# Reordered column-sum matmuls for the RMS statistics and a finer split of the last output pieces in the final norm

A Trainium2 kernel in Tile, reviewed for correctness before it was run.

## The reference

~~~python
import math
import jax, jax.numpy as jnp
from jax import lax
import numpy as np
D_MODEL = 1024
BATCH = 1
SEQ = 1024
DEPTH = 1
DA_HEADS = 4
DA_HEAD_DIM = 64
DA_Q_BLOCK = 128
SW_HEADS = 8
SW_KV_HEADS = 2
SW_HEAD_DIM = 64
SW_WINDOW = 128
D_FF = 2816
CONV_WIDTH = 3
EPS = 1e-6
NEG_INF = -1e30
N_BRANCHES = 2
DA_QK_WIDTH = DA_HEADS * 2 * DA_HEAD_DIM
DA_V_WIDTH = DA_HEADS * 2 * DA_HEAD_DIM
SW_Q_WIDTH = SW_HEADS * SW_HEAD_DIM
SW_KV_WIDTH = SW_KV_HEADS * SW_HEAD_DIM
IN_SPLITS = (DA_QK_WIDTH, DA_QK_WIDTH, DA_V_WIDTH, SW_Q_WIDTH, SW_KV_WIDTH, SW_KV_WIDTH, D_MODEL, D_MODEL)
IN_COLS = 3 * DA_QK_WIDTH + SW_Q_WIDTH + 2 * SW_KV_WIDTH + N_BRANCHES * D_MODEL
kernel_name = "hybrid_diffattn_swa_sinks_convffn"
def rmsnorm(x, w):
    xf = x.astype(jnp.float32)
    y = xf * lax.rsqrt(jnp.mean(xf * xf, axis=-1, keepdims=True) + EPS)
    return (y * w.astype(jnp.float32)).astype(x.dtype)
def alibi_slopes(n_heads):
    h = jnp.arange(1, n_heads + 1, dtype=jnp.float32)
    return jnp.exp2(-8.0 * h / n_heads)
def split_cols(proj):
    idx = []
    acc = 0
    for w in IN_SPLITS[:-1]:
        acc += w
        idx.append(acc)
    return jnp.split(proj, idx, axis=-1)
def diff_attention(q, k, v, lam, lam_init, subln_w):
    B, S, _ = q.shape
    H, d = DA_HEADS, DA_HEAD_DIM
    nb = S // DA_Q_BLOCK
    q = q.reshape(B, S, H, 2, d)
    k = k.reshape(B, S, H, 2, d)
    v = v.reshape(B, S, H, 2 * d)
    slopes = alibi_slopes(H)
    qb = jnp.moveaxis(q.reshape(B, nb, DA_Q_BLOCK, H, 2, d), 1, 0)
    key_pos = jnp.arange(S)
    scale = d ** -0.5
    def block(args):
        q_blk, i = args
        s = jnp.einsum('bqhcd,bshcd->bhcqs', q_blk, k, preferred_element_type=jnp.float32) * scale
        q_pos = i * DA_Q_BLOCK + jnp.arange(DA_Q_BLOCK)
        dist = q_pos[:, None] - key_pos[None, :]
        logits = s - slopes[:, None, None, None] * dist.astype(jnp.float32)
        logits = jnp.where(dist >= 0, logits, NEG_INF)
        p = jax.nn.softmax(logits, axis=-1)
        a = p[:, :, 0] - lam * p[:, :, 1]
        return jnp.einsum('bhqs,bshe->bqhe', a.astype(v.dtype), v)
    o = lax.map(block, (qb, jnp.arange(nb)))
    o = jnp.moveaxis(o, 0, 1).reshape(B, S, H, 2 * d)
    o = rmsnorm(o, subln_w) * (1.0 - lam_init)
    return o.reshape(B, S, H * 2 * d)
def sliding_window_attention(q, k, v, sinks):
    B, S, _ = q.shape
    W, KVH, d = SW_WINDOW, SW_KV_HEADS, SW_HEAD_DIM
    G = SW_HEADS // KVH
    nb = S // W
    qb = q.reshape(B, nb, W, KVH, G, d)
    def windows(t):
        tb = t.reshape(B, nb, W, KVH, d)
        tpad = jnp.concatenate([jnp.zeros_like(tb[:, :1]), tb], axis=1)
        return jnp.concatenate([tpad[:, :-1], tpad[:, 1:]], axis=2)
    kw, vw = windows(k), windows(v)
    s = jnp.einsum('bnqkgd,bnskd->bnkgqs', qb, kw, preferred_element_type=jnp.float32) * (d ** -0.5)
    q_loc = jnp.arange(W) + W
    k_loc = jnp.arange(2 * W)
    dist = q_loc[:, None] - k_loc[None, :]
    key_abs = jnp.arange(nb)[:, None] * W + k_loc[None, :] - W
    valid = ((dist >= 0) & (dist < W))[None, :, :] & (key_abs >= 0)[:, None, :]
    slopes = alibi_slopes(SW_HEADS).reshape(KVH, G)
    logits = s - slopes[:, :, None, None] * dist.astype(jnp.float32)
    logits = jnp.where(valid[None, :, None, None], logits, NEG_INF)
    sink = jnp.broadcast_to(sinks.astype(jnp.float32).reshape(KVH, G, 1, 1), logits.shape[:-1] + (1,))
    p = jax.nn.softmax(jnp.concatenate([logits, sink], axis=-1), axis=-1)[..., :-1]
    o = jnp.einsum('bnkgqs,bnskd->bnqkgd', p.astype(v.dtype), vw)
    return o.reshape(B, S, KVH * G * d)
def conv_ffn(xn, w_up, conv_w, conv_b, w_down):
    S = xn.shape[1]
    u = xn @ w_up
    upad = jnp.pad(u, ((0, 0), (CONV_WIDTH - 1, 0), (0, 0)))
    c = conv_b
    for j in range(CONV_WIDTH):
        c = c + upad[:, j:j + S] * conv_w[j]
    gate, val = jnp.split(c, 2, axis=-1)
    return (jax.nn.silu(gate) * val) @ w_down
def setup_inputs(seed: int = 0) -> dict:
    key = jax.random.key(seed)
    ks = jax.random.split(key, 18)
    f32 = jnp.float32
    nrm = lambda k, shape, s: jax.random.normal(k, shape, f32) * s
    return {
        "x": nrm(ks[0], (BATCH, SEQ, D_MODEL), 1.0),
        "norm_mix_w": 1.0 + nrm(ks[1], (DEPTH, D_MODEL), 0.02),
        "w_in": nrm(ks[2], (DEPTH, D_MODEL, IN_COLS), D_MODEL ** -0.5),
        "lambda_q1": nrm(ks[3], (DEPTH, DA_HEAD_DIM), 0.1),
        "lambda_k1": nrm(ks[4], (DEPTH, DA_HEAD_DIM), 0.1),
        "lambda_q2": nrm(ks[5], (DEPTH, DA_HEAD_DIM), 0.1),
        "lambda_k2": nrm(ks[6], (DEPTH, DA_HEAD_DIM), 0.1),
        "subln_w": 1.0 + nrm(ks[7], (DEPTH, 2 * DA_HEAD_DIM), 0.02),
        "sinks": nrm(ks[8], (DEPTH, SW_HEADS), 0.5),
        "w_br_da": nrm(ks[9], (DEPTH, DA_V_WIDTH, D_MODEL), DA_V_WIDTH ** -0.5),
        "w_br_sw": nrm(ks[10], (DEPTH, SW_Q_WIDTH, D_MODEL), SW_Q_WIDTH ** -0.5),
        "w_mix_out": nrm(ks[11], (DEPTH, D_MODEL, D_MODEL), D_MODEL ** -0.5),
        "norm_ffn_w": 1.0 + nrm(ks[12], (DEPTH, D_MODEL), 0.02),
        "w_up": nrm(ks[13], (DEPTH, D_MODEL, 2 * D_FF), D_MODEL ** -0.5),
        "conv_w": nrm(ks[14], (DEPTH, CONV_WIDTH, 2 * D_FF), CONV_WIDTH ** -0.5),
        "conv_b": nrm(ks[15], (DEPTH, 2 * D_FF), 0.02),
        "w_down": nrm(ks[16], (DEPTH, D_FF, D_MODEL), D_FF ** -0.5),
        "norm_final_w": 1.0 + nrm(ks[17], (D_MODEL,), 0.02),
    }
def reference(x, norm_mix_w, w_in, lambda_q1, lambda_k1, lambda_q2, lambda_k2, subln_w, sinks,
              w_br_da, w_br_sw, w_mix_out, norm_ffn_w, w_up, conv_w, conv_b, w_down, norm_final_w):
    for l in range(DEPTH):
        lam_init = 0.8 - 0.6 * math.exp(-0.3 * l)
        xn = rmsnorm(x, norm_mix_w[l])
        proj = xn @ w_in[l]
        da_q, da_k, da_v, sw_q, sw_k, sw_v, g_da, g_sw = split_cols(proj)
        lam = (jnp.exp(jnp.sum(lambda_q1[l].astype(jnp.float32) * lambda_k1[l].astype(jnp.float32)))
               - jnp.exp(jnp.sum(lambda_q2[l].astype(jnp.float32) * lambda_k2[l].astype(jnp.float32)))
               + lam_init)
        y_da = diff_attention(da_q, da_k, da_v, lam, lam_init, subln_w[l])
        y_sw = sliding_window_attention(sw_q, sw_k, sw_v, sinks[l])
        merged = jax.nn.sigmoid(g_da) * (y_da @ w_br_da[l]) + jax.nn.sigmoid(g_sw) * (y_sw @ w_br_sw[l])
        x = x + merged @ w_mix_out[l]
        xn = rmsnorm(x, norm_ffn_w[l])
        x = x + conv_ffn(xn, w_up[l], conv_w[l], conv_b[l], w_down[l])
    return rmsnorm(x, norm_final_w)
_drawn_inputs = setup_inputs
def setup_inputs(seed=0):
    import zlib
    import numpy as np
    out = dict(_drawn_inputs(seed))
    spreads = {}
    factors = {'norm_mix_w': 3.219,
     'lambda_q1': 4.548,
     'lambda_k1': 3.298,
     'lambda_q2': 64.0,
     'subln_w': 6.116,
     'sinks': 32.133,
     'norm_ffn_w': 4.194,
     'conv_b': 4.136,
     'norm_final_w': 8.241}
    for name, (base, spread) in spreads.items():
        noise = np.random.default_rng([zlib.crc32(name.encode()), seed]).standard_normal(out[name].shape)
        drawn = base * np.exp(spread * noise) if base else spread * noise
        out[name] = __import__('jax').numpy.asarray(drawn.astype(out[name].dtype))
    for name, factor in factors.items():
        out[name] = (out[name] * factor).astype(out[name].dtype)
    return out
~~~

## The kernel before

This version passed the check below.

Parts that the change does not touch are left out, as marked.

~~~python
import math
from contextlib import ExitStack, nullcontext
import numpy as np
import concourse.bass as bass
import concourse.tile as tile
from concourse import mybir
from concourse.masks import make_identity
F32 = mybir.dt.float32
F32R = mybir.dt.float32r
AF = mybir.ActivationFunctionType
ALU = mybir.AluOpType
PSUM = bass.MemoryType.PSUM
DRAM = bass.MemoryType.DRAM
P = 128
D = 1024
T = 1024
KC = D // P
NB = T // P
H2 = 512
DFF = 2816
NF = DFF // P
EPS = 1e-6
RAW = 3
HP, HPB, HR = 19, 9, 9
STORE = (1,9)
DEFER = (4,8)
N1 = 6
LPAD, RPAD = 480, 480
LAM_INIT = 0.2
HALVES = ((2,), (0, 0, 0, 0, 1, 1, 0, 0), (0, 0, 0, 0, 1, 0, 1, 1), (0, 0, 0, 0, 1, 0, 1, 1), (0, 0, 0, 1, 1, 0, 1, 0),
          (1, 0, 1, 1, 0, 1, 0, 0), (1, 0, 1, 1, 0, 1, 1, 0), (4,))
NEGMASK = 1e30
C_NM, C_NF, C_NO, C_CB, C_CW, C_SUB, C_QS, C_SINK, C_LAM = 0, 8, 16, 24, 68, 200, 201, 205, 213
NVEC = C_LAM + 256
class Trunk:
# ... lines 36 to 47 left out
    def tl(self, pool, shape, tag, dt=F32, **kw):
        return pool.tile(shape, dt, tag=tag, name=self.name(tag), **kw)
# ... lines 50 to 52 left out
    def ahead(self, n):
        while len(self.wq) < n and self.wsrc and (self.wsrc[0][1] != "pair" or self.uw):
            src, nk, *eng = self.wsrc.pop(0)
            if nk == "sums":
# ... lines 57 to 60 left out
            elif nk == "pair":
                first, skip = eng or (False, 0)
                self.wq.append(self.split_pair(*self.sum_pair(src, first), skip))
            else:
                self.wq.append(self.load_w(src, nk, *eng))
        if self.deep and self.wsrc and len(self.wsrc[0]) == 2 and not isinstance(self.wsrc[0][1], str):
            src, nk = self.wsrc[0]
            self.wsrc[0] = src, nk, None, None, self.load_raw(src, nk)
    def sum_pair(self, src, first=False, idle=None):
        nc = self.nc
        g = self.tl(self.wp, [P, 2, 4, P], "raw", bufs=RAW)
        nc.sync.dma_start(g.rearrange("p a k c -> p (a k) c"), src[0])
        v = self.tl(self.wp, [P, 2, 4, P], "raw", bufs=RAW) if first and not idle else self.tl(self.uw, [P, 2, 4, P], idle or "rv", bufs=2)
        nc.sync.dma_start(v.rearrange("p a k c -> p (a k) c"), src[1])
        sa, sb = (self.tl(self.sfp[0], [P, 2, 4, P], self.sfp[1]) for _ in range(2))
        tt = nc.gpsimd.tensor_tensor
        tt(sa[:, 0], v[:, 0], v[:, 1], ALU.add)
        tt(sa[:, 1], sa[:, 0], g[:, 0], ALU.subtract)
        tt(sb[:, 0], g[:, 0], v[:, 0], ALU.subtract)
        tt(sb[:, 1], g[:, 1], sa[:, 1], ALU.subtract)
        return g, v, sa, sb
    def split_pair(self, g, v, sa, sb, skip=0, end=4):
        nc = self.nc
        ops = {}
        for pool, h, l, src, names in ((self.wp, "wh", "wl", g, ("A11", "A12")), (self.uw, "sh", "sl", sa, ("S1", "S2")),
                                       (self.uw, "sh", "sl", sb, ("S3", "S4")), (self.wp, "wh", "wl", v[:, 1:2], ("A22",)))[skip:end]:
            n = len(names)
            hi = self.tl(pool, [P, n, 4, P], h, F32R)
            nc.scalar.copy(hi, src)
            lo = self.tl(pool, [P, n, 4, P], l, F32R)
            nc.vector.tensor_tensor(lo, src, hi.bitcast(F32), ALU.subtract)
            for i, name in enumerate(names):
                ops[name] = hi[:, i], lo[:, i]
        return ops
    def load_raw(self, src, nk):
        raw = self.tl(self.wp, [P, nk, P], "raw", bufs=RAW)
        self.nc.sync.dma_start(raw.rearrange("p (m k) c -> p m k c", m=src.shape[1]) if len(src.shape) == 4 else raw, src)
        return raw
    def load_w(self, src, nk=KC, eng=None, pool=None, raw=None):
        nc = self.nc
        if raw is None:
            raw = self.load_raw(src, nk)
        pool, h, l = pool or (self.wp, "wh", "wl")
        wh = self.tl(pool, [P, nk, P], h, F32R)
        self.hi = nc.scalar.copy(wh, raw)
        wl = self.tl(pool, [P, nk, P], l, F32R)
        self.lo = (eng or nc.vector).tensor_tensor(wl, raw, wh.bitcast(F32), ALU.subtract)
        return wh, wl
    def mm3_both(self, ps, w, act, kcs=range(KC), late=(), o=0):
        kcs = list(kcs)
        early = [k for k in kcs if k not in late]
        for ks in (early, list(late)):
            for hf in range(2):
                if ks:
                    self.mm3(ps[:, hf * H2:(hf + 1) * H2], w, act, hf, ks, ks[0] == kcs[0], ks[-1] == kcs[-1], o)
    def mm3(self, ps, w, act, half, kcs=range(KC), first=True, last=True, o=0):
        nc = self.nc
        wh, wl = w
        kcs = list(kcs)
        for n, kc in enumerate(kcs):
            ah, al = act(kc, half)
            nc.tensor.matmul(ps, wh[:, kc + o, :], ah, start=first and n == 0, stop=False)
            nc.tensor.matmul(ps, wh[:, kc + o, :], al, start=False, stop=False)
            nc.tensor.matmul(ps, wl[:, kc + o, :], ah, start=False, stop=last and n == len(kcs) - 1)
    def col_sums(self, ps, sqs, n, c0):
        for b in range(n):
            for k, sq in enumerate(sqs):
                self.nc.tensor.matmul(ps[:, c0 + b:c0 + b + 1], sq[:, b * P:(b + 1) * P], self.ones,
                                      start=k == 0, stop=k == len(sqs) - 1)
    def rstd_cols(self, ssq_ps, n, width):
        nc = self.nc
        ms = self.tl(self.st, [P, 8], "ms")
        nc.vector.tensor_scalar(ms[:, :n], ssq_ps[:, :n], 1.0 / width, EPS, ALU.mult, ALU.add)
        rs = self.tl(self.st, [P, 8], "rs", bufs=2)
        self.pow = nc.gpsimd.tensor_tensor(rs[:, :n], ms[:, :n], self.mhalf[:, :n], ALU.pow)
        return rs
    def spread(self, ps, rs, b0, n=4):
        for b in range(n):
            self.nc.tensor.transpose(ps[:, b * P:(b + 1) * P], rs[:, b0 + b:b0 + b + 1].to_broadcast([P, P]), self.ident)
    def run(self):
        nc, tc = self.nc, self.tc
        with ExitStack() as ctx:
            for side, n in (("left", LPAD), ("right", RPAD)):
                pad = ctx.enter_context(tc.tile_pool(name=f"pad_{side}", bufs=1, side=side))
                pad.tile([P, n // 4], F32, name=f"pad_{side}_t")
            self.cp = ctx.enter_context(tc.tile_pool(name="cp", bufs=1))
            self.st = ctx.enter_context(tc.tile_pool(name="st", bufs=4))
            self.dp = ctx.enter_context(tc.tile_pool(name="dp", bufs=1, space=DRAM))
            self.ident = self.cp.tile([P, P], F32, name="ident")
            make_identity(nc, self.ident)
            self.ones = self.cp.tile([P, 1], F32, name="ones")
            nc.gpsimd.memset(self.ones, 1.0)
            self.mhalf = self.cp.tile([P, 8], F32, name="mhalf")
            nc.gpsimd.memset(self.mhalf, -0.5)
            self.vecs = self.cp.tile([P, NVEC], F32, name="vecs")
            warm = self.cp.tile([P, 1], F32, name="warm")
            nc.scalar.activation(warm, self.ones, AF.Exp)
            nc.scalar.dma_start(self.vecs, self.vecs_d)
            self.rstd = self.cp.tile([P, T], F32, name="rstd")
            self.gd = self.dp.tile([16, P, T], F32, name="gd")
            self.x2d = self.dp.tile([8, P, T], F32, name="x2d")
            self.hd = self.dp.tile([NF, P, T], F32, name="hd")
            self.yd = self.dp.tile([8, P, T], F32, name="yd")
            self.wp = ctx.enter_context(tc.tile_pool(name="wp", bufs=2))
            self.qd = self.dp.tile([18, 2, P, T], F32, name="qd")
            self.xctx = ExitStack()
            self.xp = self.xctx.enter_context(tc.tile_pool(name="xp", bufs=1, side="right", reuse_waits="tile"))
            self.plan()
            self.project()
            self.pctx = ExitStack()
            self.psS = self.pctx.enter_context(tc.tile_pool(name="psS", bufs=2, space=PSUM, reuse_waits="tile"))
            self.psG = self.pctx.enter_context(tc.tile_pool(name="psG", bufs=2, space=PSUM, reuse_waits="tile"))
            self.psT = self.pctx.enter_context(tc.tile_pool(name="psT", bufs=2, space=PSUM, reuse_waits="tile"))
            gctx = ExitStack()
            self.gpool = gctx.enter_context(tc.tile_pool(name="gp", bufs=2, reuse_waits="tile"))
            self.attention()
            self.rest(gctx)
    def plan(self):
        self.kind = {m: "q" if m < 4 or 12 <= m < 16 else "k" if m < 8 or m == 16 else "v" if m < 18 else "g" for m in range(34)}
        self.plain = [0, 4, 8, 18, 20]
        self.pairs = [(1, 5), (9, 2), (6, 10), (3, 7), (11, 12), (13, 16), (17, 14), (15, 19)]
        gates = list(range(21, 34))
        self.back = []
        todo = [(m, hf) for m in gates for hf in range(2)]
        for steps in HALVES:
            self.back.append([[todo.pop(0) for _ in range(n)] for n in steps])
        assert not todo
        src = [(self.w_in[m], KC) for m in self.plain]
        src += [((self.w_in[a], self.w_in[b]), "pair") for a, b in self.pairs]
        src += [(self.w_in[m], KC) for m in gates]
        src += [(self.w_br[m], KC) for m in range(KC)]
        self.mix_order = [m for k in range(4) for m in (k, k + 4)]
        src += [(self.w_mix[m], KC) for m in self.mix_order]
        src += [((self.w_up[j], self.w_up[j + NF]), "pair") for j in range(NF)]
# ... lines 195 to 197 left out
        pairs = [(self.w_dn[m, :, N1:N1 + 8, :], self.w_dn[m + 4, :, N1:N1 + 8, :]) for m in range(4)]
        src.insert(len(src) - 2, (pairs[0], "sums"))
        src += [(self.w_dn[m, :, N1:N1 + 8, :], 8) for m in range(4)]
        src += [(pairs[0], "rest")] + [(p, "pair", True, 1) for p in pairs[1:]]
        src += [(self.w_dn[m, :, N1 + 8:, :], n2) for _ in range(2) for m in range(KC)]
        self.wsrc, self.wq, self.deep = src, [], False
    def project(self):
        nc, tc = self.nc, self.tc
        self.xh = [self.xp.tile([P, T], F32R, name=f"xh{k}") for k in range(KC)]
        self.xl = [self.xp.tile([P, T], F32R, name=f"xl{k}") for k in range(KC)]
        self.xact = lambda kc, hf: (self.xh[kc][:, hf * H2:(hf + 1) * H2], self.xl[kc][:, hf * H2:(hf + 1) * H2])
        with ExitStack() as ctx:
            e = ctx.enter_context
            psA = self.psT = e(tc.tile_pool(name="psA", bufs=8, space=PSUM, reuse_waits="tile"))
            tx = e(tc.tile_pool(name="tx", bufs=1, side="right", reuse_waits="tile"))
            self.uw = e(tc.tile_pool(name="uwa", bufs=2, reuse_waits="tile"))
            self.sfp = e(tc.tile_pool(name="sfa", bufs=2, reuse_waits="tile")), "sf"
            ts = [[[tx.tile([P, T], F32R, name=f"t{n}{p}{k}") for p in "hl"] for n in ("13", "42")] for k in range(4)]
            acc = self.rstd
            rows = [k + 4 * i for k in range(4) for i in range(2)]
            xr, ws = {}, []
# ... lines 219 to 235 left out
            def parts(k):
                for n, r in enumerate((k, k + 4)):
                    self.split(*ts[k][n], xr[r])
            with tc.tile_pool(name="xrp", bufs=6, reuse_waits="tile") as xrp:
                def load(kc, cuts=((0, T),)):
                    x = xr[kc] = self.tl(xrp, [P, T], "xr")
                    for a, b in cuts:
# ... lines 243 to 246 left out
                        nc.vector.scalar_tensor_tensor(self.xl[kc][:, a:b], x[:, a:b], wcol(kc), self.xh[kc][:, a:b].bitcast(F32), ALU.mult, ALU.subtract)
                    for n in range(len(ws)):
                        blocks(n, [kc])
                def square(kc):
                    x = xr[kc]
                    if kc == rows[0]:
                        nc.scalar.activation(acc, x, AF.Square)
                    else:
                        sq = self.tl(self.sfp[0], [P, T], "sf")
                        nc.scalar.activation(sq, x, AF.Square)
                        nc.vector.tensor_tensor(acc, acc, sq, ALU.add)
                    nc.scalar.mul(x, x, wcol(kc))
                wcol = lambda kc: self.vecs[:, C_NM + kc:C_NM + kc + 1]
                for i, kc in enumerate(rows[:6]):
                    load(kc, ((0, H2), (H2, T)) if i == 0 else ((0, T),))
                    if i in (1, 3):
                        ws.append(self.load_w(*self.wsrc.pop(0), pool=(self.uw, "sh", "sl") if i == 3 else None))
                        blocks(len(ws) - 1, rows[:i + 1])
                for kc in rows[:2]:
                    square(kc)
# ... lines 267 to 271 left out
                ssq = bank()
                self.col_sums(ssq, [acc], NB, 0)
                rs = self.rstd_cols(ssq, 8, D)
                wg = self.next_w()
# ... lines 276 to 300 left out
            tp = e(tc.tile_pool(name="tpa", bufs=1, reuse_waits="tile"))
            for m in self.plain[3:]:
                for hf, p in enumerate(pg):
                    g = self.tl(tp, [P, H2], ("u3", "u4")[hf])
                    nc.scalar.copy(g, p)
# ... lines 306 to 311 left out
            prods = (("P1", "A11", "B11"), ("P2", "A12", "B21"), ("P5", "S1", "T1"), ("P7", "S3", "T3"), ("P3", "S4", "B22"),
                     ("P6", "S2", "T2"), ("P4", "A22", "T4"))
            for j, ms in enumerate(self.pairs):
                w = self.next_w()
                pp = {}
# ... lines 317 to 321 left out
                for m, u in zip(ms, us):
                    if self.kind[m] == "g":
                        nc.sync.dma_start(self.gd[m - 18], u)
                    else:
                        nc.gpsimd.tensor_tensor(u, u, self.rstd, ALU.mult)
                        self.keep(m, u, (tp, "hi"))
        self.uw = None
# ... lines 329 to 356 left out
    def attention(self):
        nc, tc = self.nc, self.tc
        with ExitStack() as ctx:
            e = ctx.enter_context
            self.ap = e(tc.tile_pool(name="ap", bufs=1, side="right", reuse_waits="tile"))
            self.fpool = e(tc.tile_pool(name="fyp", bufs=1, side="right", reuse_waits="tile"))
            ap = self.ap
            lt = self.tl(self.gpool, [P, 64], "g", bufs=2)
            ls = self.st.tile([P, 4], F32, name="ls")
# ... lines 366 to 370 left out
            self.neglam = self.cp.tile([P, 1], F32, name="neglam")
            nc.vector.tensor_tensor(self.neglam, ls[:, 3:4], ls[:, 2:3], ALU.subtract)
            nc.vector.tensor_scalar(self.neglam, self.neglam, LAM_INIT, None, ALU.subtract)
            self.nsink = self.cp.tile([P, 8], F32, name="nsink")
            nc.vector.tensor_scalar(self.nsink, self.vecs[:, C_SINK:C_SINK + 8], -1.0, None, ALU.mult)
            self.subw = self.cp.tile([P, 1], F32, name="subw")
            nc.vector.tensor_scalar(self.subw, self.vecs[:, C_SUB:C_SUB + 1], 1.0 - LAM_INIT, None, ALU.mult)
            self.bias = ap.tile([P, T + 256], F32, name="bias")
# ... lines 379 to 414 left out
    def flush(self, keep):
        while len(self.stores) > keep:
            self.nc.scalar.dma_start(*self.stores.pop(0))
    def back_half(self, m, hf):
# ... lines 419 to 425 left out
    def q_stacks(self, u):
        r = []
        for m in ((u,), (12, 13), (14, 15))[max(u - 3, 0)]:
            for c in range(2):
                a, b = slice(c * 64, c * 64 + 64), slice(64 - c * 64, 128 - c * 64)
                s = self.tl(self.ap, [P, T], "u", F32R, bufs=11)
                for part, to in enumerate((a, b)):
                    self.nc.sync.dma_start(s[to].bitcast(F32), self.qd[m, part, a])
                r.append(s)
# ... lines 435 to 461 left out
    def da_at(self, r):
# ... lines 463 to 466 left out
        for part in range(2):
            j = 2 * r + 1
            self.nc.gpsimd.memset(t[j // 4, part][:, j % 4, 0:P].bitcast(F32), 0.0)
        return t
    def da_step(self, h, i, st, aT):
# ... lines 472 to 478 left out
        for c in range(2):
# ... lines 480 to 484 left out
            L = self.tl(ap, [P, T], "L", bufs=4)
# ... lines 486 to 513 left out
    def da_norm(self, h, y):
        nc, ap = self.nc, self.ap
        sqs, s0 = [], self.s0
        for hf in range(2):
            sqs.append(self.tl(ap, [P, H2], "sq", bufs=1))
            nc.scalar.activation(sqs[hf], y[:, hf * H2:(hf + 1) * H2], AF.Square)
            if hf == 0:
                ssq = self.tl(self.psT, [P, H2], "t")
                self.col_sums(ssq, sqs, 4, 0)
        box = []
        def sums():
            self.col_sums(ssq, sqs[1:], 4, 4)
            r0, t = (self.tl(self.st, [P, NB], "ms") for _ in range(2))
            nc.vector.reciprocal(r0, s0)
            nc.vector.tensor_tensor(t, r0, r0, ALU.mult)
            nc.vector.tensor_tensor(t, t, ssq[:, :NB], ALU.mult)
            rs = self.rstd_cols(t, 8, P)
            nc.gpsimd.tensor_tensor(rs, rs, r0, ALU.mult)
            box.append(rs)
        def half(hf):
# ... lines 534 to 540 left out
    def sw_v(self, v32):
        nc = self.nc
        self.vsw = [self.tl(self.ap, [P, 4, 2, 2, 64], "v", F32R, bufs=3) for _ in range(2)]
        for n, t in enumerate(self.vsw):
            ps = self.tl(self.psT, [P, 4, 2, 64], "t")
            for b in range(4):
# ... lines 547 to 550 left out
    def sw_step(self, g, n, st):
# ... lines 552 to 558 left out
        L = self.tl(ap, [P, 4, 256], "L", bufs=4)
# ... lines 560 to 578 left out
        for b in range(nblk):
# ... lines 580 to 586 left out
            parts.append((hi, lo))
        for b, (hi, lo) in enumerate(parts):
            kb = k0 // P + b
            va = self.vsw[kb // 4][:, kb % 4, g]
            for m, pt in enumerate((hi, lo)):
                nc.tensor.matmul(po, va, pt, start=b == 0 and m == 0, stop=b == nblk - 1 and m == 1)
        t = self.tl(self.gpool, [P, 4, P], "g", bufs=2)[0:64]
# ... lines 594 to 600 left out
    def rest(self, gctx):
        nc, tc = self.nc, self.tc
        with ExitStack() as ctx:
# ... lines 604 to 606 left out
            with gctx, ExitStack() as bctx:
                yrp = bctx.enter_context(tc.tile_pool(name="yrp", bufs=4, reuse_waits="tile"))
                yp = bctx.enter_context(tc.tile_pool(name="yp", bufs=1, reuse_waits="tile"))
                bp = bctx.enter_context(tc.tile_pool(name="bp", bufs=2, reuse_waits="tile"))
                parts = []
                for c in range(8):
# ... lines 613 to 615 left out
                    parts.append(self.split(*(yp.tile([P, T], F32R, name=f"y{p}{c}") for p in "hl"), r))
# ... lines 617 to 620 left out
                mp = mctx.enter_context(tc.tile_pool(name="mp", bufs=1, side="right", reuse_waits="tile"))
                for m in range(KC):
                    w = self.next_w()
                    gs = []
                    for br in range(2):
                        g = self.tl(bp, [P, T], "gr", bufs=4)
                        nc.sync.dma_start(g, self.gd[8 * br + m])
                        i = nc.gpsimd.tensor_tensor(g, g, self.rstd, ALU.mult)
                        if m == 0:
                            tc.add_manual_dep(i.ins, self.last.ins.name, mybir.DependencyInfo(mybir.DependencyClass.Sync, mybir.DependencyReason.DATA),
# ... lines 631 to 637 left out
                    for hf in range(2):
# ... lines 639 to 641 left out
                        nc.vector.tensor_tensor(g, g, ps, ALU.mult)
                    (nc.vector if m == KC - 1 else nc.gpsimd).tensor_tensor(gs[0], gs[0], gs[1], ALU.add)
                    a = mp.tile([P, T], F32R, name=f"mh{m}")
                    b = mp.tile([P, T], F32R, name=f"ml{m}")
# ... lines 646 to 656 left out
    def mix(self, mh, ml, mctx):
        nc, tc = self.nc, self.tc
        self.fctx = ExitStack()
        self.cpl = self.fctx.enter_context(tc.tile_pool(name="cpl", bufs=2, reuse_waits="tile"))
        self.xctx2 = ExitStack()
        xc = self.xctx2.enter_context(tc.tile_pool(name="xc", bufs=1, reuse_waits="tile"))
        self.B = {}
        xt = {(n, k, p): xc.tile([P, w], F32R, name=f"{n}_{k}{p}") for n, w in (("B11", H2), ("B21", H2), ("T13", T), ("B22", H2)) for k in range(4) for p in "hl"}
        self.sfp = self.xctx2.enter_context(tc.tile_pool(name="sfp", bufs=2, reuse_waits="tile")), "sf"
        self.t42 = [self.tl(self.cpl, [P, T], "c") for _ in range(2)] + [self.tl(self.sfp[0], [P, T], "t42", bufs=1)]
        acc = self.rstd
        mact = lambda kc, hf: (mh[kc][:, hf * H2:(hf + 1) * H2], ml[kc][:, hf * H2:(hf + 1) * H2])
        self.tctx = ExitStack()
        xtp = self.tctx.enter_context(tc.tile_pool(name="xtp", bufs=2, reuse_waits="tile"))
        xw = {}
        for i, m in enumerate(self.mix_order):
            x2 = self.tl(xtp, [P, T], "x2")
            nc.sync.dma_start(x2, self.xT[m])
# ... lines 675 to 682 left out
            if i == 0:
                nc.scalar.activation(acc, x2, AF.Square)
            if i == 6:
                pair = self.sum_pair(self.wsrc.pop(0)[0], True)
            if i % 2:
                self.operands(xt, xtp, xw, i // 2)
            for hf in range(2 if i else 0):
                sq = self.tl(xtp, [P, H2], "t", bufs=3)
                nc.scalar.activation(sq, x2[:, hf * H2:(hf + 1) * H2], AF.Square)
                nc.gpsimd.tensor_tensor(acc[:, hf * H2:(hf + 1) * H2], acc[:, hf * H2:(hf + 1) * H2], sq, ALU.add)
        self.flush(0)
        mctx.close()
# ... lines 695 to 716 left out
    def product(self, ps, a, b, ks=range(4), first=True, last=True, skip=False):
        nc = self.nc
        ks = list(ks)
        ah, al = a
        for n, k in enumerate(ks):
            bh, bl = self.B[b, k]
            nc.tensor.matmul(ps, ah[:, k, :], bh, start=first and n == 0, stop=False, skip_group_check=skip)
            nc.tensor.matmul(ps, ah[:, k, :], bl, start=False, stop=False, skip_group_check=skip)
            nc.tensor.matmul(ps, al[:, k, :], bh, start=False, stop=last and n == len(ks) - 1, skip_group_check=skip)
    def hidden(self, pair):
        nc, tc = self.nc, self.tc
        with ExitStack() as ctx:
            e = ctx.enter_context
            psF = e(tc.tile_pool(name="psF", bufs=8, space=PSUM, reuse_waits="tile"))
            self.psT = psF
            xc2 = e(tc.tile_pool(name="xc2", bufs=1, side="right", reuse_waits="tile"))
            self.uw = e(tc.tile_pool(name="uw", bufs=3, side="right", reuse_waits="tile"))
# ... lines 734 to 738 left out
            for j in range(NF):
                w, ps = ready.pop(j) if j else (w0, {})
                if j == 0:
# ... lines 742 to 744 left out
                    for k in range(4):
                        hi, lo = self.split(*(xc2.tile([P, T], F32R, name=f"T42_{k}{p}") for p in "hl"), self.t42[k])
                        self.B["T4", k], self.B["T2", k] = ((hi[:, c], lo[:, c]) for c in (slice(0, H2), slice(H2, T)))
                    self.tctx.close()
                    tp = e(tc.tile_pool(name="tp", bufs=2, side="right", reuse_waits="tile"))
                    ssq = self.tl(psF, [P, H2], "t")
                    for n, (name, a, b) in enumerate(prods[:5]):
                        self.product(ps[name], w[a], b, (3,), first=False)
                        if n == 4:
# ... lines 754 to 756 left out
                if j == NF - 1:
                    with tc.high_priority(50):
                        for k, r in enumerate(raw):
                            for hf in range(2):
                                h = self.tl(self.uw, [P, 2, H2], ("sh", "sl", "rv", "rv", "sh", "sl")[2 * k + hf], F32R, **({"bufs": 2} if k == 1 else {}))
# ... lines 762 to 777 left out
                if j < NF - 1:
                    w, ps = ready[j + 1] = self.next_w(), {}
                    if j == NF - 2:
                        raw = [self.tl(self.sfp[0], [P, T], "t42", bufs=1)] + [self.tl(self.sfp[0], [P, T], "sf") for _ in range(2)]
                        for k, r in enumerate(raw):
                            nc.sync.dma_start(r, self.hd[k])
                    for name, a, b in prods[:2 if j == 0 else 0]:
# ... lines 785 to 797 left out
    def open_down(self):
        tc = self.tc
        self.dctx = ExitStack()
        self.hrp = self.dctx.enter_context(tc.tile_pool(name="hrp", bufs=HR, reuse_waits="tile"))
        self.hp = self.dctx.enter_context(tc.tile_pool(name="hp", bufs=HP, reuse_waits="tile"))
# ... lines 803 to 834 left out
    def conv(self, m, us, tp, after=None):
        nc = self.nc
        nc.gpsimd.memset(us[:, 0:2], 0.0)
        i = (nc.vector if m % NF == 0 else nc.gpsimd).tensor_tensor(us[:, 2:], us[:, 2:], self.rstd, ALU.mult)
        if after is not None:
            self.tc.add_manual_dep(i.ins, after.ins.name, mybir.DependencyInfo(mybir.DependencyClass.Sync, mybir.DependencyReason.DATA), reason="later")
# ... lines 841 to 846 left out
    def down(self):
        nc, tc = self.nc, self.tc
        with ExitStack() as ctx:
            e = ctx.enter_context
            psD = self.psD = e(tc.tile_pool(name="psD", bufs=4, space=PSUM, reuse_waits="tile"))
            xp = e(tc.tile_pool(name="x3p", bufs=1, side="right", reuse_waits="tile"))
            self.uw = e(tc.tile_pool(name="uwd", bufs=2, side="right", reuse_waits="tile"))
            self.hpb = e(tc.tile_pool(name="hpb", bufs=HPB, side="right", reuse_waits="tile"))
            self.sfp = self.cpl, "c"
            self.B = {}
            tt = nc.vector.tensor_tensor
            bank = lambda n: self.tl(psD, [P, H2], "dy"[n])
            x3 = xp.tile([P, KC, T], F32, name="x3")
            col = lambda m, hf: x3[:, m, hf * H2:(hf + 1) * H2]
            def mms(ps, w, hf, js, a=0, b=H2, each=None):
                for n, j in enumerate(js):
                    h, l = (t[:, a:b] for t in self.hs[hf, j])
                    for i, (v, x) in enumerate(((w[0], h), (w[0], l), (w[1], h))):
                        nc.tensor.matmul(ps, v[:, n, :], x, start=n == i == 0, stop=n == len(js) - 1 and i == 2)
                    if each:
                        each(n)
# ... lines 868 to 873 left out
            n = N1 // 2
            for i, (m, c) in enumerate(self.pieces):
                if i % 2 == 0:
                    with tc.high_priority(150 if i < 4 else 0):
# ... lines 878 to 880 left out
                for hf in range(2):
                    if c == 0:
                        pss[m, hf] = bank(hf)
                    js = range(n * c, n * c + n)
                    for q, j in enumerate(js):
                        h, l = self.hs[hf, j]
                        for p, (v, x) in enumerate(((w[0], h), (w[0], l), (w[1], h))):
                            nc.tensor.matmul(pss[m, hf], v[:, q, :], x, start=c == q == p == 0, stop=c == 1 and q == n - 1 and p == 2 and (m > 3 or hf > 0))
                if i in (2, 8):
                    ms = slice(4 - i // 8 * 4, 8 - i // 8 * 4)
                    nc.sync.dma_start(x3[:, ms], self.x2d[ms].rearrange("m p t -> p m t"))
                for _ in range(n if i < 2 else 1):
                    if preps:
# ... lines 894 to 896 left out
                if i in STORE:
                    with tc.issue_after(self.load.ins):
                        self.late.pop(0)()
                if i == len(self.pieces) - 1:
                    sums.pop(0)()
                if c == 1:
                    for hf in range(m < 4, 2):
                        x = col(m, hf)
                        tt(x, x, pss[m, hf], ALU.add)
            assert not preps
            ys = []
            for m in range(4):
                wh, wl = self.next_w()
                y, ps = bank(1), pss[m, 0]
                ys.append(y)
                self.product(y, (wh[:, 0:4], wl[:, 0:4]), "B11", skip=True)
                self.product(ps, (wh[:, 4:8], wl[:, 4:8]), "B21", first=False)
                for p in (y, ps):
                    tt(col(m, 0), col(m, 0), p, ALU.add)
                if sums:
                    sums.pop(0)()
            late = [(hf, j) for hf in range(2) for j in range(N1 + 8, NF)]
            for m, y in enumerate(ys):
                w = self.next_w()
                ps = bank(0)
                self.product(ps, w["S1"], "T1")
                for x in (col(m, 1), col(m + 4, 1)):
                    tt(x, x, ps, ALU.add)
                self.product(y, w["S2"], "T2", first=False, skip=True)
                tt(col(m, 1), col(m, 1), y, ALU.add)
                ps = bank(0)
                self.product(ps, w["S4"], "B22")
                tt(col(m, 1), col(m, 1), ps, ALU.add)
                self.product(y, w["S3"], "T3", first=False, skip=True)
                for hf in range(2):
                    tt(col(m + 4, hf), col(m + 4, hf), y, ALU.add)
                ps = bank(0)
                self.product(ps, w["A22"], "T4")
                tt(col(m + 4, 0), col(m + 4, 0), ps, ALU.subtract)
                for _ in range(4):
                    hf, j = late.pop(0)
                    self.load_h(j, hf)
            acc = self.tl(self.uw, [P, 2, H2], "sh")
            js = range(N1 + 8, NF)
            q = H2 // 2
            def evac(ps, m, hf, a=0, b=H2):
                x = x3[:, m, hf * H2 + a:hf * H2 + b]
                tt(x, x, ps, ALU.add)
                sum_ = acc[:, hf, a:b]
                sq = sum_ if m == 0 else self.tl(self.uw, [P, b - a], "sl")
                nc.scalar.activation(sq, x, AF.Square)
                if m and (m < KC - 1 or not hf):
                    tt(sum_, sum_, sq, ALU.add)
                nc.scalar.mul(x, x, self.vecs[:, C_NO + m:C_NO + m + 1])
                return sq
            tail = []
            for hf in range(2):
                for m in range(KC if hf == 0 else KC - 2):
                    w = self.next_w()
                    ps = bank(m % 2)
                    mms(ps, w, hf, js)
                    evac(ps, m, hf)
                    for _ in range(1 if m < 4 else len(tail)):
                        if tail:
                            tail.pop(0)()
                if hf == 0:
                    tail = self.last_norm(psD, [acc[:, 0]], x3, 0, 0, H2, ((0, 2, nc.vector), (6, 8, nc.gpsimd), (2, 4, nc.vector), (4, 6, nc.vector)))
            ws = [(m, self.next_w()) for m in (KC - 2, KC - 1)]
            for a, b in ((0, q), (q, H2)):
                for m, w in ws:
                    ps = bank(m % 2)[:, :q]
                    mms(ps, w, 1, js, a, b, lambda n, m=m: tail.pop(0)() if a and n == (4 if m < KC - 1 else 2) else None)
                    sq = evac(ps, m, 1, a, b)
                tail = self.last_norm(psD, [acc[:, 1, a:b], sq], x3, H2, a, b, ((0, 1, nc.vector), (1, 3, nc.vector), (6, 8, nc.gpsimd), (3, 6, nc.vector)) if a else
                                      ((0, 3, nc.gpsimd), (3, 5, nc.vector), (5, 8, nc.vector)))
            for f in tail:
                f()
        self.dctx.close()
        self.fctx.close()
    def last_norm(self, psD, sqs, x3, t0, a, b, pieces):
        nc = self.nc
        n, box = (b - a) // P, []
        def sums():
            ssq = self.tl(psD, [P, H2], "d")
            self.col_sums(ssq, sqs, n, 0)
            box.append(self.rstd_cols(ssq, n, D))
        def spread():
            ps = self.tl(psD, [P, H2], "d")
            self.spread(ps, box[0], 0, n)
            ps2 = self.tl(psD, [P, H2], "y")
            self.spread(ps2, box[0], 0, n)
            rs = self.rstd[:, t0 + a:t0 + b]
            nc.scalar.copy(rs, ps2[:, :b - a])
            box.extend((ps, rs))
        def scale(i):
            ps, rs = box[1:]
            for m0, m1, eng in pieces[i:i + 1]:
                x = x3[:, m0:m1, t0 + a:t0 + b]
                r = rs if eng is nc.gpsimd else ps[:, :b - a]
                eng.tensor_tensor(x, x, r.unsqueeze(1).to_broadcast([P, m1 - m0, b - a]), ALU.mult)
                (nc.scalar if i % 2 else nc.sync).dma_start(
                    self.out[m0:m1, :, t0 + a:t0 + b].rearrange("m p t -> p m t"), x)
        def rest():
            spread()
            for i in range(len(pieces)):
                scale(i)
        return [sums, rest] if b - a < H2 else [sums, spread] + [lambda i=i: scale(i) for i in range(len(pieces))]
def _chunks(w):
    k, n = w.shape
    return np.ascontiguousarray(w.reshape(k // P, P, n // P, P).transpose(2, 1, 0, 3))
def _cols(v):
    return np.ascontiguousarray(v.reshape(-1, P).T)
def _bias():
    p = np.arange(P, dtype=np.float32)[:, None]
    d = 896 + p - np.arange(T, dtype=np.float32)[None, :]
    da = np.where(d >= 0, d, np.float32(NEGMASK))
    d = 128 + p - np.arange(256, dtype=np.float32)[None, :]
    sw = np.where((d >= 0) & (d < 128), d, np.float32(NEGMASK))
    return np.concatenate([da, sw], 1).astype(np.float32)
def kernel(x, norm_mix_w, w_in, lambda_q1, lambda_k1, lambda_q2, lambda_k2, subln_w, sinks,
           w_br_da, w_br_sw, w_mix_out, norm_ffn_w, w_up, conv_w, conv_b, w_down, norm_final_w):
    import concourse.bacc as _bacc
    from concourse.bass_utils import run_bass_kernel_spmd as _run
    a = lambda t: np.asarray(t)
    rep = lambda v: np.broadcast_to(a(v).reshape(1, -1), (P, a(v).size))
    qs = np.empty((P, 4), np.float32)
    for h in range(8):
        qs[64 * (h % 2):64 * (h % 2) + 64, h // 2] = -0.125 * 2.0 ** (h + 1)
    cw = a(conv_w)[0].reshape(3, 2 * NF, P).transpose(2, 1, 0).reshape(P, -1)
    vecs = np.concatenate(
        [_cols(a(norm_mix_w)[0]), _cols(a(norm_ffn_w)[0]), _cols(a(norm_final_w)), _cols(a(conv_b)[0]), cw,
         a(subln_w)[0].reshape(P, 1), qs, rep(sinks), rep(lambda_q1), rep(lambda_k1), rep(lambda_q2), rep(lambda_k2)], 1)
    ins = {
        "xT": np.ascontiguousarray(a(x)[0].T).reshape(KC, P, T),
        "w_in": _chunks(a(w_in)[0]),
        "w_br": _chunks(np.concatenate([a(w_br_da)[0], a(w_br_sw)[0]], 0)),
        "w_mix": _chunks(a(w_mix_out)[0]),
        "w_up": _chunks(a(w_up)[0]),
        "w_down": _chunks(a(w_down)[0]),
# ... lines 1036 to 1040 left out
    for name, v in ins.items():
        arrays[f"in_{name}"] = v
        args.append(nc.dram_tensor(f"in_{name}", v.shape, mybir.dt.from_np(v.dtype), kind="ExternalInput").ap())
    out = nc.dram_tensor("out_T", (KC, P, T), F32, kind="ExternalOutput").ap()
# ... lines 1045 to 1050 left out
~~~

## The change

The end of the kernel waits on the sum of squares of the final RMSNorm, which adds an accumulated tile `acc` and the last chunk's own `sq`. Walking the operands in the outer loop of `col_sums` lets TensorE finish all column sums of `acc` before `sq` is ready, so only the short second pass remains on the critical path. `skip_group_check` is set for calls with several operands because their column groups now interleave. The last vector piece of the closing scale is also cut from three chunks to two plus one, so that the final store is smaller.

~~~diff
--- before.py
+++ after.py
@@ -122,12 +122,12 @@
             nc.tensor.matmul(ps, wh[:, kc + o, :], ah, start=first and n == 0, stop=False)
             nc.tensor.matmul(ps, wh[:, kc + o, :], al, start=False, stop=False)
             nc.tensor.matmul(ps, wl[:, kc + o, :], ah, start=False, stop=last and n == len(kcs) - 1)
     def col_sums(self, ps, sqs, n, c0):
-        for b in range(n):
-            for k, sq in enumerate(sqs):
+        for k, sq in enumerate(sqs):
+            for b in range(n):
                 self.nc.tensor.matmul(ps[:, c0 + b:c0 + b + 1], sq[:, b * P:(b + 1) * P], self.ones,
-                                      start=k == 0, stop=k == len(sqs) - 1)
+                                      start=k == 0, stop=k == len(sqs) - 1, skip_group_check=len(sqs) > 1)
     def rstd_cols(self, ssq_ps, n, width):
         nc = self.nc
         ms = self.tl(self.st, [P, 8], "ms")
         nc.vector.tensor_scalar(ms[:, :n], ssq_ps[:, :n], 1.0 / width, EPS, ALU.mult, ALU.add)
@@ -966,9 +966,9 @@
                 for m, w in ws:
                     ps = bank(m % 2)[:, :q]
                     mms(ps, w, 1, js, a, b, lambda n, m=m: tail.pop(0)() if a and n == (4 if m < KC - 1 else 2) else None)
                     sq = evac(ps, m, 1, a, b)
-                tail = self.last_norm(psD, [acc[:, 1, a:b], sq], x3, H2, a, b, ((0, 1, nc.vector), (1, 3, nc.vector), (6, 8, nc.gpsimd), (3, 6, nc.vector)) if a else
+                tail = self.last_norm(psD, [acc[:, 1, a:b], sq], x3, H2, a, b, ((0, 1, nc.vector), (1, 3, nc.vector), (6, 8, nc.gpsimd), (3, 5, nc.vector), (5, 6, nc.vector)) if a else
                                       ((0, 3, nc.gpsimd), (3, 5, nc.vector), (5, 8, nc.vector)))
             for f in tail:
                 f()
         self.dctx.close()
~~~

## The check

The check is the build for the chip, then a run in the instruction-level simulator with its race detector on. The run must end, and the outputs must be finite and agree with the reference within bounds. The ways it can end:

A. it passes
B. a data race: two accesses to the same memory (SBUF, PSUM or DRAM) that nothing orders, a PSUM bank conflict among them
C. a semaphore race: a wait that different increments can meet, or an increment or clear that is not ordered with a wait and can change what the wait sees
D. deadlock or hang: instructions wait on each other for ever, whether the build finds the cycle, the simulator stops, or the run times out
E. NaN or inf turns up in an output or on the way
F. wrong values: finite, but they differ from the reference by more than the check allows
G. a read of memory that was never written or still holds another tile's data, or an access out of bounds
H. the build refuses the kernel: no space, an operand or instruction that the hardware rules do not allow, or a check of the builder such as low-precision accumulation
I. the chip stops the program with an error

## The review, before the run

**Accumulation in `col_sums` (highest risk).** The output of step (k, b) is one fp32 column, `ps[:, c0 + b:c0 + b + 1]`, on all 128 partitions. All columns of a call lie in one PSUM bank. The flag is `start=k == 0`.

The Trainium skill's PSUM page says a starting matmul clears the written bits of the whole 2 KiB bank on every quadrant it writes, not only those of its own column. A later non-starting matmul adds where the bit is set and overwrites where it is clear.

The old order finished column b, both operands, before column b+1 started, so a clear could only hit finished columns. The new order opens every column before any second operand arrives.

Callers visible in the listing:
- `self.col_sums(ssq, [acc], NB, 0)` has one operand, so order is irrelevant.
- `da_norm` calls with `sqs` while it holds one tile, then with `sqs[1:]`, again one tile. Safe.
- `last_norm` for the first half passes `[acc[:, 0]]`. Safe.
- `last_norm(psD, [acc[:, 1, a:b], sq], ...)` passes two operands, with `n = (b - a) // P` = 256/128 = 2.

Trace of the two-operand call:
1. k=0, b=0, start: column 0 = sum of `acc`, bit 0 set.
2. k=0, b=1, start: clears the bank's bits, including bit 0. Column 1 = sum of `acc`, bit 1 set.
3. k=1, b=0, no start: bit 0 is clear, so column 0 is overwritten with the sum of `sq` alone.
4. k=1, b=1, no start: bit 1 is set, so column 1 is correct.

In `evac` the last chunk for `hf` = 1 is not added into `acc` (`if m and (m < KC - 1 or not hf)`). So `acc` holds chunks 0 to 6 and `sq` holds chunk 7. Column 0 therefore keeps 128 of 1024 squares, while `rstd_cols(ssq, n, D)` still divides by 1024.

The mean square is about one eighth of the true one, and rstd is about sqrt(8) = 2.8 times too large. The call runs for a=0 and a=256, so tokens 512–639 and 768–895 come out about 2.8 times too big. That is 256 of 1024 tokens, all finite.

**The group check.** `skip_group_check=len(sqs) > 1` turns off the group check exactly where groups interleave. It does not change the start flags or the bits. The use in `product(y, ..., skip=True)` is different: there one group in bank `y` is read and later resumed, and no other start hits that bank meanwhile.

**Reads of uninitialised PSUM.** Both columns are written before `ssq_ps[:, :n]` is read, so no NaN arises. The value stays positive and EPS is added, so the power of -0.5 is finite.

**Ordering and races.** All matmuls into `ssq` are on TensorE in program order, and Tile orders the vector read after them. The bank is a fresh "d" tile. `sq` and `acc` slices are tracked tiles. No semaphore is written by hand.

**PSUM slots.** `psD` has four slots each for "d" and "y", eight banks in all. The change allocates nothing new.

**Piece split.** `(0,1), (1,3), (6,8), (3,5), (5,6)` covers chunks 0 to 7 once each. `rest` loops over `len(pieces)`, so the fifth piece runs. Queue parity sends it through `nc.sync`. The broadcast shape follows `m1 - m0`, and the GpSimd piece still reads `rs` from SBUF. This part is sound.

**Tail closures.** The a=0 call returns `[sums, rest]`, and the two chunk loops of the second quarter pop one each. The last list is drained by `for f in tail`. The counts are unchanged.

**Least trusted place:** the loop order in `col_sums` with `start=k == 0` and two columns in one bank. It passes only if a start clears no more than its own column, which contradicts the documented zero region.

Chances: A 5%, B 1%, C 0.5%, D 1%, E 1%, F 88%, G 1%, H 2%, I 0.5%.

Forecast: F.

## The result

The version gave wrong values.

~~~text
output 0 (1, 1024, 1024): relative error 9.222e-01 (under 2e-2 is asked for); farthest at (0, 624, 785): 111.75794982910156 for 31.82875633239746
~~~

## Why

**The fault.** `col_sums` now walks operands in the outer loop and columns in the inner one, and still passes `start=k == 0`. Every column of a call is one fp32 column of the same PSUM bank. The Trainium skill's PSUM page says a starting matmul clears the written bits, not the data, of the whole 2 KiB bank on the quadrants it writes. A non-starting matmul then adds where the bit is set and overwrites where it is clear.

Of the calls printed, only one has two operands and more than one column: `self.last_norm(psD, [acc[:, 1, a:b], sq], x3, H2, a, b, ...)`. There `n, box = (b - a) // P, []` gives n = 256 / 128 = 2. The order is:

1. k=0, b=0, start: column 0 takes the sum of `acc`, and its bit is set.
2. k=0, b=1, start: the whole bank's bits are cleared, column 0's among them. Column 1 takes its sum of `acc`.
3. k=1, b=0, no start: column 0's bit is clear, so the sum of `sq` replaces the sum of `acc`.
4. k=1, b=1, no start: column 1's bit is set, so it adds correctly.

For the second half, `if m and (m < KC - 1 or not hf)` leaves chunk 7 out of `acc`, so column 0 keeps only chunk 7's 128 squares. `rstd_cols(ssq, n, D)` still divides by 1024. The scale comes out about sqrt(8) = 2.83 times too large in the first 128 tokens of each 256-token piece, that is 512–639 and 768–895.

**The message.** The farthest element is token 624, inside 512–639. Its ratio is 111.758 / 31.829 = 3.51. That means chunk 7 held about 1/12.3 of that token's squares instead of the average 1/8, a plausible extreme. If the relative error is a ratio of L2 norms, 256 of 1024 tokens scaled by 2.83 give sqrt(1/4) × 1.83 = 0.91, against 0.922 reported. The message does not define the measure, so this is agreement rather than proof.

**Why nothing stopped it earlier.** `skip_group_check=len(sqs) > 1` is set exactly for the call whose groups interleave. It alters neither a start flag nor a written bit. Whether the group check would have refused the kernel without it is not shown.

**Repair.** No repair is printed. One is to restore the old nesting, with `for b in range(n):` outside, and to drop `skip_group_check`. Each column then finishes both operands before the next start, so no start in the call clears the bit of an open column. The earlier version had this nesting and passed. That nesting together with the new piece list was not run.

A repair that keeps the new order would start only on the first matmul of a call, with `start=k == 0 and b == 0`. Later columns then find their bits clear and overwrite on their first matmul, and the second pass adds. The PSUM page describes this idiom for groups on disjoint columns. The group check may have to be skipped for single-operand calls too. This was not run.

Restoring the check alone would not mend the sums.

**Unrelated lines.** The split of `(3, 6, nc.vector)` into `(3, 5, nc.vector), (5, 6, nc.vector)` covers the same chunks once each, and `rest` runs over `len(pieces)`. It cannot change a scale.

**Not settled.** Calls of `col_sums` in lines left out could be affected too. The size and place of the error do not require it, but only the farthest element is reported.

## On a chip

Yes: on trn2 the same overwriting would occur, giving wrong output for those 256 tokens with no error raised. The skill's PSUM page rests this on measurement: a second start in the same bank and quadrant clears the first group's bits, and the next non-starting matmul of that group overwrites its partial sum.

## The review in hindsight

The review forecast F and named the cause. The deciding step was the four-line trace of the two-operand call, in particular "k=0, b=1, start: clears the bank's bits, including bit 0", followed by the overwrite at k=1, b=0. It first sorted the visible callers by operand count, which left one call to trace, and took n = 2 from `(b - a) // P`.

It also read `evac` closely enough to see that column 0 keeps chunk 7 alone, and so predicted tokens 512–639 and 768–895. The reported token 624 falls in the first range. The factor of "about 2.8" is an average; the farthest element shows 3.51, which fits a token whose chunk 7 is lighter than average.

It rightly treated `skip_group_check` as leaving the hardware state untouched, and cleared the piece split.

## What to carry to other kernels

When a loop over accumulating matmuls is reordered, list the start flags in issue order for each PSUM bank and quadrant. A start clears the written bits of the whole bank there, so a second group's start makes an open group's next matmul overwrite its partial sum. Check whether each group finishes before the next start in its bank and quadrant. Where only the first matmul starts, check that it writes every quadrant that the later groups write, and that the groups use disjoint columns. Treat a newly added flag that skips the group check as a reason to do this trace, since the flag does not change what the matmuls do.
